# Attention softmax: sink folded into the score block as an extra column, negated scores with a running minimum, and a reordered slot schedule

A Trainium2 kernel in raw Bass, reviewed for correctness before it was run.

## The reference

~~~python
import jax, jax.numpy as jnp
from jax import lax
import numpy as np
D_MODEL = 1024
BATCH = 1
SEQ = 2048
DEPTH = 2
DEC_BATCH = 1
DEC_SEQ = 32
PAST_LEN = 1024
CHUNK = 64
N_HEADS = 16
HEAD_DIM = 64
N_KV_HEADS = 4
GQA_GROUP = N_HEADS // N_KV_HEADS
ATTN_WIDTH = N_HEADS * HEAD_DIM
KV_WIDTH = N_KV_HEADS * HEAD_DIM
WINDOW = 128
WINDOW_CHUNKS = WINDOW // CHUNK
POOL_WIDTH = D_MODEL
POOL_WINDOWS = (2, 4, 8, 16)
N_POOL_GROUPS = len(POOL_WINDOWS)
POOL_GROUP_WIDTH = POOL_WIDTH // N_POOL_GROUPS
POOL_HIST = max(POOL_WINDOWS) - 1
N_POOL_LAYERS = (DEPTH + 1) // 2
N_ATTN_LAYERS = DEPTH // 2
NORM_EPS = 1e-6
MASK_VALUE = -1e30
kernel_name = "chunk_streaming_pool_swa_hybrid_step"
def rms_norm(x, g):
    xf = x.astype(jnp.float32)
    y = xf * lax.rsqrt(jnp.mean(xf * xf, axis=-1, keepdims=True) + NORM_EPS)
    return (y * g.astype(jnp.float32)).astype(x.dtype)
def alibi_slopes():
    h = jnp.arange(1, N_HEADS + 1, dtype=jnp.float32)
    return jnp.exp2(-8.0 * h / N_HEADS)
def modulation(c, w, b):
    m = jnp.einsum('bd,de->be', jax.nn.silu(c), w) + b
    return jnp.split(m, 3, axis=-1)
def multiscale_pool(u, hist, hist_pos):
    B, T, E = u.shape
    u_ext = jnp.concatenate([hist.astype(u.dtype), u], axis=1)
    valid = jnp.concatenate([(hist_pos >= 0).astype(jnp.float32), jnp.ones((T,), jnp.float32)])
    cs = jnp.concatenate([jnp.zeros((B, 1, E), jnp.float32), jnp.cumsum(u_ext.astype(jnp.float32), axis=1)], axis=1)
    cv = jnp.concatenate([jnp.zeros((1,), jnp.float32), jnp.cumsum(valid)])
    uf = u.astype(jnp.float32)
    outs = []
    for g, w in enumerate(POOL_WINDOWS):
        sl = slice(g * POOL_GROUP_WIDTH, (g + 1) * POOL_GROUP_WIDTH)
        lo = POOL_HIST + 1 - w
        s = cs[:, POOL_HIST + 1:, sl] - cs[:, lo:lo + T, sl]
        n = cv[POOL_HIST + 1:] - cv[lo:lo + T]
        outs.append(s / n[None, :, None] - uf[..., sl])
    return jnp.stack(outs, axis=2), u_ext[:, -POOL_HIST:]
def pool_mixer(h, hist, hist_pos, w_in, w_grp, scale, w_out):
    B, T, _ = h.shape
    u, gate = jnp.split(h @ w_in, 2, axis=-1)
    pooled, new_hist = multiscale_pool(u, hist, hist_pos)
    z = jnp.einsum('btgc,gcd->btgd', pooled, w_grp.astype(jnp.float32)).reshape(B, T, POOL_WIDTH)
    z = z * scale.astype(jnp.float32)
    y = (z.astype(h.dtype) * jax.nn.silu(gate)) @ w_out
    return y, new_hist
def qkv_gate(h, w_in):
    B, T, _ = h.shape
    p = h @ w_in
    q, k, v, gate = jnp.split(p, [ATTN_WIDTH, ATTN_WIDTH + KV_WIDTH, ATTN_WIDTH + 2 * KV_WIDTH], axis=-1)
    return (q.reshape(B, T, N_KV_HEADS, GQA_GROUP, HEAD_DIM),
            k.reshape(B, T, N_KV_HEADS, HEAD_DIM),
            v.reshape(B, T, N_KV_HEADS, HEAD_DIM), gate)
def band_attend(q, k, v, qpos, kpos, sinks):
    s = jnp.einsum('bnqkgd,bnskd->bnkgqs', q.astype(jnp.float32), k.astype(jnp.float32)) * (HEAD_DIM ** -0.5)
    slopes = alibi_slopes().reshape(N_KV_HEADS, GQA_GROUP)
    dist = jnp.abs(qpos[:, :, None] - kpos[:, None, :]).astype(jnp.float32)
    qc = qpos[:, :, None] // CHUNK
    kc = kpos[:, None, :] // CHUNK
    allowed = (kpos[:, None, :] >= 0) & (kc <= qc) & (kc >= qc - WINDOW_CHUNKS)
    s = s - slopes[None, None, :, :, None, None] * dist[None, :, None, None]
    s = jnp.where(allowed[None, :, None, None], s, MASK_VALUE)
    sink = sinks.astype(jnp.float32).reshape(N_KV_HEADS, GQA_GROUP)[None, None, :, :, None]
    m = jnp.maximum(jnp.max(s, axis=-1), sink)
    p = jnp.exp(s - m[..., None])
    denom = jnp.sum(p, axis=-1) + jnp.exp(sink - m)
    return jnp.einsum('bnkgqs,bnskd->bnqkgd', p / denom[..., None], v.astype(jnp.float32))
def attn_prompt(h, w_in, sinks, w_out):
    B, T, _ = h.shape
    NC = T // CHUNK
    q, k, v, gate = qkv_gate(h, w_in)
    pad = WINDOW_CHUNKS * CHUNK
    def band(a):
        ap = jnp.pad(a, ((0, 0), (pad, 0), (0, 0), (0, 0))).reshape(B, NC + WINDOW_CHUNKS, CHUNK, N_KV_HEADS, HEAD_DIM)
        return jnp.concatenate([ap[:, j:j + NC] for j in range(WINDOW_CHUNKS + 1)], axis=2)
    qb = q.reshape(B, NC, CHUNK, N_KV_HEADS, GQA_GROUP, HEAD_DIM)
    qpos = jnp.arange(T, dtype=jnp.int32).reshape(NC, CHUNK)
    kpos = jnp.concatenate([qpos + (j - WINDOW_CHUNKS) * CHUNK for j in range(WINDOW_CHUNKS + 1)], axis=1)
    o = band_attend(qb, band(k), band(v), qpos, kpos, sinks).reshape(B, T, ATTN_WIDTH)
    y = (o.astype(h.dtype) * jax.nn.silu(gate)) @ w_out
    return y, k[:, -WINDOW:], v[:, -WINDOW:]
def attn_sample(h, k_cache, v_cache, w_in, sinks, w_out):
    B, T, _ = h.shape
    L = k_cache.shape[1]
    q, k, v, gate = qkv_gate(h, w_in)
    k_all = jnp.concatenate([k_cache.astype(k.dtype), k], axis=1)
    v_all = jnp.concatenate([v_cache.astype(v.dtype), v], axis=1)
    qpos = PAST_LEN + jnp.arange(T, dtype=jnp.int32)
    kpos = jnp.concatenate([PAST_LEN - L + jnp.arange(L, dtype=jnp.int32), qpos])
    o = band_attend(q[:, None], k_all[:, None], v_all[:, None], qpos[None], kpos[None], sinks)
    o = o[:, 0].reshape(B, T, ATTN_WIDTH)
    y = (o.astype(h.dtype) * jax.nn.silu(gate)) @ w_out
    return y, k_all[:, -L:], v_all[:, -L:]
def setup_inputs(seed: int = 0) -> dict:
    key = jax.random.key(seed)
    ks = jax.random.split(key, 18)
    nrm = jax.random.normal
    f32 = jnp.float32
    return {
        "x_prompt": nrm(ks[0], (BATCH, SEQ, D_MODEL), f32),
        "x_sample": nrm(ks[1], (DEC_BATCH, DEC_SEQ, D_MODEL), f32),
        "c_prompt": nrm(ks[2], (BATCH, D_MODEL), f32),
        "c_sample": nrm(ks[3], (DEC_BATCH, D_MODEL), f32),
        "cache_pool": nrm(ks[4], (N_POOL_LAYERS, DEC_BATCH, POOL_HIST, POOL_WIDTH), f32),
        "cache_k": nrm(ks[5], (N_ATTN_LAYERS, DEC_BATCH, min(WINDOW, PAST_LEN), N_KV_HEADS, HEAD_DIM), f32),
        "cache_v": nrm(ks[6], (N_ATTN_LAYERS, DEC_BATCH, min(WINDOW, PAST_LEN), N_KV_HEADS, HEAD_DIM), f32),
        "norm_g": 1.0 + 0.1 * nrm(ks[7], (DEPTH, D_MODEL), f32),
        "ada_w": 0.5 * D_MODEL ** -0.5 * nrm(ks[8], (DEPTH, D_MODEL, 3 * D_MODEL), f32),
        "ada_b": 0.02 * nrm(ks[9], (DEPTH, 3 * D_MODEL), f32),
        "pool_w_in": D_MODEL ** -0.5 * nrm(ks[10], (N_POOL_LAYERS, D_MODEL, 2 * POOL_WIDTH), f32),
        "pool_w_grp": POOL_GROUP_WIDTH ** -0.5 * nrm(ks[11], (N_POOL_LAYERS, N_POOL_GROUPS, POOL_GROUP_WIDTH, POOL_GROUP_WIDTH), f32),
        "pool_scale": 1.0 + 0.1 * nrm(ks[12], (N_POOL_LAYERS, POOL_WIDTH), f32),
        "pool_w_out": POOL_WIDTH ** -0.5 * nrm(ks[13], (N_POOL_LAYERS, POOL_WIDTH, D_MODEL), f32),
        "attn_w_in": D_MODEL ** -0.5 * nrm(ks[14], (N_ATTN_LAYERS, D_MODEL, 2 * ATTN_WIDTH + 2 * KV_WIDTH), f32),
        "attn_sinks": nrm(ks[15], (N_ATTN_LAYERS, N_HEADS), f32),
        "attn_w_out": ATTN_WIDTH ** -0.5 * nrm(ks[16], (N_ATTN_LAYERS, ATTN_WIDTH, D_MODEL), f32),
        "final_g": 1.0 + 0.1 * nrm(ks[17], (D_MODEL,), f32),
    }
def reference(x_prompt, x_sample, c_prompt, c_sample, cache_pool, cache_k, cache_v,
              norm_g, ada_w, ada_b, pool_w_in, pool_w_grp, pool_scale, pool_w_out,
              attn_w_in, attn_sinks, attn_w_out, final_g):
    def trunk(x, c, sample):
        B = x.shape[0]
        pool_states, k_states, v_states = [], [], []
        for i in range(DEPTH):
            j = i // 2
            shift, scale, gate = modulation(c, ada_w[i], ada_b[i])
            h = rms_norm(x, norm_g[i]) * (1 + scale[:, None]) + shift[:, None]
            if i % 2 == 0:
                if sample:
                    hist = cache_pool[j]
                    hist_pos = PAST_LEN - POOL_HIST + jnp.arange(POOL_HIST, dtype=jnp.int32)
                else:
                    hist = jnp.zeros((B, POOL_HIST, POOL_WIDTH), h.dtype)
                    hist_pos = jnp.arange(POOL_HIST, dtype=jnp.int32) - POOL_HIST
                y, st = pool_mixer(h, hist, hist_pos, pool_w_in[j], pool_w_grp[j], pool_scale[j], pool_w_out[j])
                pool_states.append(st)
            else:
                if sample:
                    y, kw, vw = attn_sample(h, cache_k[j], cache_v[j], attn_w_in[j], attn_sinks[j], attn_w_out[j])
                else:
                    y, kw, vw = attn_prompt(h, attn_w_in[j], attn_sinks[j], attn_w_out[j])
                k_states.append(kw)
                v_states.append(vw)
            x = x + gate[:, None] * y
        return rms_norm(x, final_g), jnp.stack(pool_states), jnp.stack(k_states), jnp.stack(v_states)
    y_prompt, pool_p, k_p, v_p = trunk(x_prompt, c_prompt, False)
    y_sample, pool_s, k_s, v_s = trunk(x_sample, c_sample, True)
    return (y_prompt, y_sample, pool_p, k_p, v_p, pool_s, k_s, v_s)
_drawn_inputs = setup_inputs
def setup_inputs(seed=0):
    import zlib
    import numpy as np
    out = dict(_drawn_inputs(seed))
    spreads = {}
    factors = {'cache_pool': 2.731, 'pool_scale': 3.215, 'attn_sinks': 8.0}
    for name, (base, spread) in spreads.items():
        noise = np.random.default_rng([zlib.crc32(name.encode()), seed]).standard_normal(out[name].shape)
        drawn = base * np.exp(spread * noise) if base else spread * noise
        out[name] = __import__('jax').numpy.asarray(drawn.astype(out[name].dtype))
    for name, factor in factors.items():
        out[name] = (out[name] * factor).astype(out[name].dtype)
    return out
~~~

## The kernel before

This version passed the check below.

Parts that the change does not touch are left out, as marked.

~~~python
from contextlib import ExitStack
import concourse.bass as bass
from concourse import mybir
F32 = mybir.dt.float32
F32R = mybir.dt.float32r
I32 = mybir.dt.int32
ALU = mybir.AluOpType
ACT = mybir.ActivationFunctionType
AX_X = mybir.AxisListType.X
P = 128
D_MODEL = 1024
KT = D_MODEL // P
SEQ = 2048
PART = 512
PARTS = SEQ // PART
SAMPLE = 32
COLS = PART + SAMPLE
TILES = PART // P
GROUPS = 4
WINDOWS = (2, 4, 8, 16)
HIST = 16
HEADS = 16
HEAD_DIM = 64
WINDOW = 128
EPS = 1e-6
BIG = 1e33
RING = 4
AHEAD = 2
LANDING = 4
SHIFT = 2
LOWEST = -3e38
U_PROMPT = 2 * HIST
U_SAMPLE = U_PROMPT + PART + 2 * HIST
U_COLS = U_SAMPLE + SAMPLE
S_COLS = HIST + PART + HIST + SAMPLE
K_CACHE = WINDOW + PART
K_NEW = K_CACHE + WINDOW
K_COLS = K_NEW + SAMPLE
R_ADA_B, R_NORM, R_FINAL, R_POOL, R_C, R_ALL = 0, 48, 64, 72, 80, 96
def slope(h):
    return 2.0 ** (-8.0 * (h + 1) / HEADS)
def spans(c0, w):
    out = []
# ... lines 44 to 49 left out
class Schedule:
# ... lines 51 to 97 left out
    def part(self, p):
# ... lines 99 to 184 left out
        def out_units(name, layer, plan):
            late, order = [], []
            def finish(u, k0):
                s.append(("U", u, k0, KT))
                s.append(("E1", u))
# ... lines 190 to 225 left out
        queue, to_norm = [None, None, None], []
        def item(g, hp, tiles):
            a = len(self.items)
            self.items.append(dict(a=a, p=p, g=g, hp=hp, tiles=tiles, sample=tiles == (4,)))
            return a
        def slot(a, evacs=(), before=(), after=()):
            first, second = [e for e in evacs if e[0] == "E1"], [e for e in evacs if e[0] == "E2"]
            out = list(before)
            if a is not None:
                early_bias = p > 0 and (self.items[a]["g"], self.items[a]["hp"]) == (0, 0)
                if self.items[a]["tiles"][0] == 0 and not early_bias:
                    out.append(("BI", p, self.items[a]["g"], self.items[a]["hp"]))
                out.append(("S", a))
            c, b = queue[0], queue[1]
            out += [("PV", c)] if c is not None else []
            out += first + to_norm + second
            out += [("OG", c)] if c is not None else []
            out += [("TR", b), ("PH", b)] if b is not None else []
            out += [("SM", a)] if a is not None else []
            out += [("split",)]
            out += [("YH", c)] if c is not None else []
            out += [("EX", a)] if a is not None else []
            out += [("PLO", b)] if b is not None else []
            out += [("YL", c)] if c is not None else []
            to_norm[:] = [("SR", a)] if a is not None else []
            out += list(after)
            queue.append(a)
            queue.pop(0)
            return out
        def rest(us, kinds_):
            for u in us:
                s.append(("U", u, 0, KT))
                norm[0] += 1
                if norm[0] in (1, 3):
# ... lines 260 to 352 left out
def trunk_kernel(nc, I, O):
    sched = Schedule()
    tiles, units, items, steps = sched.tiles, sched.units, sched.items, sched.steps
    with ExitStack() as ctx:
        def sb(name, shape, dt=F32):
            return ctx.enter_context(nc.sbuf_tensor(name, shape, dt))
        def ps(name, shape):
            return ctx.enter_context(nc.psum_tensor(name, shape, F32))
        def sem(name):
            return ctx.enter_context(nc.semaphore(name))
        x_res = sb("x_res", [P, KT, COLS])
        h_all_hi = sb("h_all_hi", [P, KT, SHIFT + COLS], F32R)
        h_all_lo = sb("h_all_lo", [P, KT, SHIFT + COLS], F32R)
        y_hi, y_lo = sb("y_hi", [P, KT, COLS], F32R), sb("y_lo", [P, KT, COLS], F32R)
        w_hi, w_lo = sb("w_hi", [P, RING, KT * P], F32R), sb("w_lo", [P, RING, KT * P], F32R)
        w_raw = sb("w_raw", [P, 2, KT * P])
        x_in = sb("x_in", [P, 2, D_MODEL])
        work = sb("work", [P, 2, 4 * 256])
        pt_hi, pt_lo = sb("pt_hi", [P, 1024], F32R), sb("pt_lo", [P, 1024], F32R)
        q_st = sb("q_st", [P, 4, COLS], F32R)
        kv_t = sb("kv_t", [P, WINDOW + COLS])
        k_hi, k_lo = sb("k_hi", [P, 2, K_COLS], F32R), sb("k_lo", [P, 2, K_COLS], F32R)
        v_st = sb("v_st", [P, 2, TILES + 3, P], F32R)
        silu_g = sb("silu_g", [P, 2, COLS])
        rstd_b = sb("rstd_b", [P, COLS])
        acc = sb("acc", [P, COLS])
        sq = sb("sq", [P, COLS])
        bias = sb("bias", [P, 4, 2 * WINDOW])
        dist = sb("dist", [P, 2 * WINDOW])
        kv_keep = sb("kv_keep", [P, GROUPS, WINDOW])
# ... lines 383 to 386 left out
        ident, ones = sb("ident", [P, P]), sb("ones", [P, P])
        prm_rows, prm = sb("prm_rows", [P, P]), sb("prm", [P, R_ALL])
        c_t, c_s = sb("c_t", [P, 16]), sb("c_s", [P, 16])
        mod = sb("mod", [P, 2, 3 * KT, 2])
        gain = sb("gain", [P, 2, KT, 2])
        wb = sb("wb", [P, 2 * KT + 5 * GROUPS, 2])
        half_ps = sb("half_ps", [P, KT])
        inv_n = sb("inv_n", [P, GROUPS, HIST])
        ramp = sb("ramp", [P, HIST])
        head16 = sb("head16", [P, HIST])
        ss, var, rstd, power = sb("ss", [P, 5]), sb("var", [P, 5]), sb("rstd", [P, 5]), sb("power", [P, 5])
        sinks, neg_sink = sb("sinks", [P, HEADS]), sb("neg_sink", [P, HEADS])
        row_max, neg_max = sb("row_max", [P, 2, 4]), sb("neg_max", [P, 2, 4])
        row_sum, sink_arg, sink_exp = sb("row_sum", [P, 2, 4]), sb("sink_arg", [P, 2, 4]), sb("sink_exp", [P, 2, 4])
        denom, recip = sb("denom", [P, 2, 4]), sb("recip", [P, 2, 4])
        flat = work[:, :, :].rearrange("p a b -> p (a b)")
        u_rows = [flat[:, i * U_COLS:(i + 1) * U_COLS] for i in range(2)]
        win = flat[:, 2 * U_COLS:2 * U_COLS + S_COLS]
        diag = flat[:, 0:5 * P].rearrange("p (t c) -> p t c", t=5)
        h_hi, h_lo = h_all_hi[:, :, SHIFT:], h_all_lo[:, :, SHIFT:]
        og = acc[:, 0:256]
        bias_flat = bias[:, :, :].rearrange("p a b -> p (a b)")
        hist_rows, mod_rows = bias_flat[0:HIST - 1, :], bias_flat[0:2, :]
        out_rows = [work[:, 0, :], work[:, 1, :], silu_g[:, :, :].rearrange("p a b -> p (a b)")[:, 0:D_MODEL], bias_flat]
        offsets = kv_t[:, 0:2 * WINDOW]
        landing = [w_raw[:, 0, :], w_raw[:, 1, :], work[:, 0, :], work[:, 1, :], x_in[:, 0, :], x_in[:, 1, :]]
        c_pairs = c_s[:, :].rearrange("p (v k) -> p k v", v=2)
        h_half = sq[0:HEAD_DIM, 0:PART]
        ps_u = [ps(f"ps_u{i}", [P, 512]) for i in range(3)]
        ps_s, ps_t, ps_o = ps("ps_s", [P, 2, 512]), ps("ps_t", [P, 2, 512]), ps("ps_o", [P, 512])
        s_flat = ps_s[:, :, :].rearrange("p a b -> p (a b)")
        t_flat = ps_t[:, :, :].rearrange("p a b -> p (a b)")
        mod_bank = {0: (ps_u[0][:, :], ps_u[1][:, :]), 1: (ps_u[2][:, :], ps_o[:, :])}
        for m in range(2, 6):
            mod_bank[m] = (ps_s[:, 0, :], ps_s[:, 1, :])
        mod_turn = [ps_u[0] if m == 0 else ps_o for m in range(6)]
        const_loaded = sem("const_loaded")
        pool_const, dve_const = sem("pool_const"), sem("dve_const")
# ... lines 425 to 435 left out
            sem("ssum_done"), sem("var_ready"), sem("rstd_ready"), sem("diag_ready"), sem("rstd_spread"), sem("rb_ready"))
        unit_done, scaled, biased, tanh_ready, gate_ready = (
            sem("unit_done"), sem("scaled"), sem("biased"), sem("tanh_ready"), sem("gate_ready"))
        pooled_ready, pooled_hi, pooled_lo = sem("pooled_ready"), sem("pooled_hi"), sem("pooled_lo")
        y_ready, yz_hi, yz_lo = sem("y_ready"), sem("yz_hi"), sem("yz_lo")
        x_new, sq_ready, acc_ready, x_scaled = sem("x_new"), sem("sq_ready"), sem("acc_ready"), sem("x_scaled")
        q_hi_ready, q_lo_ready = sem("q_hi_ready"), sem("q_lo_ready")
        k_prev, k_hi_half, k_lo_half, k_hi_ready, k_lo_ready = (
            sem("k_prev"), sem("k_hi_half"), sem("k_lo_half"), sem("k_hi_ready"), sem("k_lo_ready"))
        v_turned, v_hi_ready, v_lo_ready, kv_nat = (
            sem("v_turned"), sem("v_hi_ready"), sem("v_lo_ready"), sem("kv_nat"))
        bias_ready = sem("bias_ready")
        s_ready, max_ready, exp_ready, sink_ready, recip_ready, norm_ready = (
            sem("s_ready"), sem("max_ready"), sem("exp_ready"), sem("sink_ready"), sem("recip_ready"), sem("norm_ready"))
        p_turned, pt_hi_ready, pt_lo_ready, pv_done = (
            sem("p_turned"), sem("pt_hi_ready"), sem("pt_lo_ready"), sem("pv_done"))
        half_ready, og_ready, yo_hi, yo_lo = sem("half_ready"), sem("og_ready"), sem("yo_hi"), sem("yo_lo")
        state_turned, state_nat = sem("state_turned"), sem("state_nat")
        out_turned, out_act, out_dve = sem("out_turned"), sem("out_act"), sem("out_dve")
        nat_stored, cache_copied = sem("nat_stored"), sem("cache_copied")
        y_stored = [sem(f"y_stored{i}") for i in range(4)]
        dve_chain, act_chain = sem("dve_chain"), sem("act_chain")
        def tile_used(eng, j):
            eng.wait_ge(unit_done, sched.last_unit[j] + 1)
        first = sched.first
        mod_at = {m: i + 1 for i, m in enumerate(sched.mods)}
# ... lines 462 to 523 left out
        def _(sp):
            def load_tile(j):
# ... lines 526 to 530 left out
                else:
                    sp.wait_ge(ada_done, first - LANDING + j + 1)
                s = raw_loaded[j % 2]
                if t[0] == "pin":
# ... lines 535 to 544 left out
                else:
                    src = I["attn_w_in"][0].rearrange("(k p) n -> p k n", p=P)
                    for half, at in enumerate((1024, 1280)):
                        sp.dma_start(dst[:, :, half * 64:half * 64 + 64],
                                     src[:, :, at + 64 * t[1]:at + 64 * t[1] + 64]).then_inc(s, 16)
            def load_ada(i):
                l, what = sched.mods[i // KT]
# ... lines 552 to 631 left out
        def _(pe):
# ... lines 633 to 652 left out
            for st in steps:
# ... lines 654 to 779 left out
                elif kind == "PS":
# ... lines 781 to 783 left out
                    src = u_last if p == 0 else u_keep
                    nc.tensor.transpose(ps_o[:, 0:P], src[:, :, :].rearrange("p k c -> p (k c)"), ident[:, :]).then_inc(state_turned, 1)
                elif kind == "VT":
                    _, p, g = st
# ... lines 788 to 799 left out
                elif kind == "S":
# ... lines 801 to 809 left out
                    for at, t, e, k0 in item_blocks(it):
# ... lines 811 to 817 left out
                        last = nc.tensor.matmul(out, q, k_lo[:, d, kc], start=False, stop=True)
                    last.then_inc(s_ready, 1)
                elif kind == "TR":
                    it = items[st[1]]
                    a = it["a"]
                    claim("t", (pt_lo_ready, a + 1))
                    pe.wait_ge(norm_ready, a + 1)
                    for at, t, e, k0 in item_blocks(it):
                        if it["sample"]:
                            r = slice(P - SAMPLE, P)
                            for kt in range(2):
                                o = (2 * kt + e) * SAMPLE
                                src = work[r, a % 2, at * 256 + kt * SAMPLE:at * 256 + kt * SAMPLE + P]
                                last = nc.tensor.transpose(t_flat[:, o:o + SAMPLE], src, ident[r, r])
                        else:
                            for kt in range(k0 // P, 2):
                                o = (4 * (at // 2) + 2 * kt + e) * P
                                last = nc.tensor.transpose(t_flat[:, o:o + P], work[:, a % 2, at * 256 + kt * P:at * 256 + (kt + 1) * P],
                                                           ident[:, :])
                    last.then_inc(p_turned, 1)
                elif kind == "PV":
                    it = items[st[1]]
                    a, p, g, d = it["a"], it["p"], it["g"], it["g"] % 2
                    claim("o", (og_ready, a + 1))
                    pe.wait_ge(pt_hi_ready, a + 1)
                    pe.wait_ge(pt_lo_ready, a + 1)
                    pe.wait_ge(v_hi_ready, GROUPS * p + g + 1)
                    pe.wait_ge(v_lo_ready, GROUPS * p + g + 1)
                    if it["sample"]:
                        r = slice(P - SAMPLE, P)
# ... lines 848 to 878 left out
        def _(dve):
            n_chain = [0]
            def link(ins):
                n_chain[0] += 1
                ins.then_inc(dve_chain, 1)
                dve.wait_ge(dve_chain, n_chain[0])
            V = nc.vector
# ... lines 886 to 903 left out
            link(V.scalar_tensor_tensor(out=c_s[:, :], in0=c_t[:, :], scalar=1.0, in1=prm[:, R_C:R_C + 16], op0=ALU.add, op1=ALU.mult))
            V.tensor_scalar(c_s[:, :], c_s[:, :], 0.5, None, ALU.mult).then_inc(c_ready, 1)
            link(V.tensor_scalar(half_ps[:, :], prm[:, R_POOL:R_POOL + KT], 0.5, None, ALU.mult))
            for st in steps:
                kind = st[0]
                if kind == "HC":
                    dve.wait_ge(const_loaded, 4 * 16)
                    link(V.tensor_scalar(neg_sink[:, :], sinks[:, :], -1.0, None, ALU.mult))
                    dve.wait_ge(prm_turned, 2)
                    V.tensor_copy(u_cache[:, :, 1:HIST], s_flat[:, 0:KT * HIST].rearrange("p (k c) -> p k c", k=KT)[:, :, 0:HIST - 1]).then_inc(prm_ready, 1)
                elif kind == "MT":
                    m = st[1]
# ... lines 916 to 921 left out
                    if what == 1:
                        link(add)
                        add = V.scalar_tensor_tensor(out=gain[:, l], in0=mod[:, l, ns, :], scalar=1.0,
                                                     in1=prm[:, R_NORM + KT * l:R_NORM + KT * (l + 1)].unsqueeze(2).to_broadcast([P, KT, 2]),
                                                     op0=ALU.add, op1=ALU.mult)
                    add.then_inc(mod_ready, 1)
                    dve.wait_ge(mod_ready, m + 1)
                elif kind == "SH":
# ... lines 930 to 1034 left out
                elif kind == "PL":
# ... lines 1036 to 1065 left out
                    V.scalar_tensor_tensor(out=sq[:, first:PART], in0=win[:, HIST + first:HIST + PART], scalar=1.0 / wdw,
                                           in1=row[:, U_PROMPT + first:U_PROMPT + PART], op0=ALU.mult, op1=ALU.subtract).then_inc(pooled_ready, 1)
                    dve.wait_ge(pooled_ready, n + 1)
                    dve.wait_ge(pooled_hi, n + 1)
                    V.tensor_tensor(q_st[:, 2 + i, 0:cols(p)], sq[:, 0:cols(p)], q_st[:, i, 0:cols(p)].bitcast(F32),
                                    ALU.subtract).then_inc(pooled_lo, 1)
                elif kind == "KS":
                    _, p, g = st
# ... lines 1074 to 1080 left out
                    if p:
                        link(V.tensor_copy(kv_t[:, 0:WINDOW], kv_keep[:, g, :]))
                    V.tensor_copy(kv_keep[:, g, :], kv_t[:, PART:PART + WINDOW]).then_inc(k_prev, 1)
                    dve.wait_ge(k_prev, n)
                    dve.wait_ge(k_hi_half, n)
# ... lines 1086 to 1091 left out
                elif kind == "VT":
# ... lines 1093 to 1104 left out
                    if p in (0, PARTS - 1):
# ... lines 1106 to 1108 left out
                        rows, b = (r, 5) if p == 0 else (slice(0, P), TILES)
                        V.tensor_copy(nat[rows, :], src[rows, b, :]).then_inc(kv_nat, 1)
                        dve.wait_ge(kv_nat, g + 1 + (4 if p else 0))
                    V.tensor_tensor(v_st[:, d, a:TILES + 1, 64:128], src[:, 0:m, 64:128],
                                    v_st[:, d, a:TILES + 1, 0:64].bitcast(F32), ALU.subtract).then_inc(v_lo_ready, 1)
                    dve.wait_ge(v_lo_ready, n)
                    a, e = (0, K_CACHE) if p else (WINDOW, K_COLS)
                    V.tensor_copy(k_lo[64:128, d, a:e], k_lo[0:64, d, a:e].bitcast(F32)).then_inc(k_lo_ready, 1)
                elif kind == "SM":
                    it = items[st[1]]
                    a, g, hp = it["a"], it["g"], it["hp"]
                    d = a % 2
                    nb = 2 * len(it["tiles"])
                    r = slice(P - SAMPLE, P) if it["sample"] else slice(0, P)
                    dve.wait_ge(s_ready, a + 1)
                    dve.wait_ge(bias_ready, 8 * it["p"] + 2 * g + hp + 1)
                    if a >= 2:
                        dve.wait_ge(p_turned, a - 1)
                    for at, t, e, k0 in item_blocks(it):
                        if it["sample"]:
                            out, src = work[r, d, at * 256:at * 256 + WINDOW + SAMPLE], s_flat[r, at * 256:at * 256 + WINDOW + SAMPLE]
                            b = bias[r, 2 * hp + e, 2 * WINDOW - WINDOW - SAMPLE:2 * WINDOW]
                        else:
                            out, src = work[:, d, at * 256 + k0:at * 256 + 256], s_flat[:, at * 256 + k0:at * 256 + 256]
                            b = bias[:, 2 * hp + e, k0:256]
                        last = V.tensor_tensor_reduce(out=out, in0=src, in1=b, scale=HEAD_DIM ** -0.5, scalar=LOWEST, op0=ALU.add,
                                                      op1=ALU.max, accum_out=row_max[r, d, at:at + 1])
                    link(last)
                    h0 = 4 * g + 2 * hp
                    nt = nb // 2
                    m2 = lambda x: x[r, d, 0:nb].rearrange("p (t e) -> p t e", e=2)
                    ns = neg_sink[r, h0:h0 + 2].unsqueeze(1).to_broadcast([r.stop - r.start, nt, 2])
                    link(V.scalar_tensor_tensor(out=m2(neg_max), in0=m2(row_max), scalar=-1.0, in1=ns, op0=ALU.mult, op1=ALU.min))
                    V.tensor_tensor(m2(sink_arg), m2(neg_max), ns, ALU.subtract).then_inc(max_ready, 1)
                elif kind == "SR":
                    it = items[st[1]]
                    a, d = it["a"], it["a"] % 2
                    nb = 2 * len(it["tiles"])
                    r = slice(P - SAMPLE, P) if it["sample"] else slice(0, P)
                    dve.wait_ge(sink_ready, a + 1)
                    link(V.tensor_tensor(denom[r, d, 0:nb], row_sum[r, d, 0:nb], sink_exp[r, d, 0:nb], ALU.add))
                    V.reciprocal(recip[r, d, 0:nb], denom[r, d, 0:nb]).then_inc(recip_ready, 1)
                elif kind == "PLO":
                    it = items[st[1]]
                    a = it["a"]
                    dve.wait_ge(pt_hi_ready, a + 1)
                    o, e = span_of(it)
                    V.tensor_tensor(pt_lo[:, o:e], t_flat[:, o:e], pt_hi[:, o:e].bitcast(F32), ALU.subtract).then_inc(pt_lo_ready, 1)
                elif kind == "OG":
                    it = items[st[1]]
                    a, p, g, hp = it["a"], it["p"], it["g"], it["hp"]
                    n = 64 if it["sample"] else 512
                    dve.wait_ge(half_ready, a + 1)
                    link(V.tensor_tensor(ps_o[0:64, 0:n], ps_o[0:64, 0:n], h_half[:, 0:n], ALU.add))
# ... lines 1163 to 1177 left out
                elif kind == "FO":
                    _, p, t = st
                    if t % 2 == 1:
# ... lines 1181 to 1186 left out
                        if n % 4 == 3:
                            dve.wait_ge(max_ready, sum(1 for x in items if x["p"] <= p))
                            if p + 1 < PARTS:
                                dve.wait_ge(x_squared, xt_at[(p + 1, 1)] + 1)
                        V.tensor_scalar(out_rows[n % 4], t_flat, rstd[:, t:t + 1], None, ALU.mult).then_inc(out_dve, 1)
        @block.scalar
        def _(act):
            A = nc.scalar.activation
            act.wait_ge(prm_turned, 1)
            A(prm[:, :], t_flat[:, 0:R_ALL], ACT.Copy).then_inc(prm_ready, 1)
            act.wait_ge(prm_ready, 1)
            A(c_t[:, :], prm[:, R_C:R_C + 16], ACT.Tanh, scale=0.5).then_inc(c_tanh, 1)
            for st in steps:
                kind = st[0]
                if kind == "W":
                    j = st[1]
                    act.wait_ge(raw_loaded[j % 2], loads[j])
                    if j >= RING:
                        tile_used(act, j - RING)
                    A(w_hi[:, j % RING, 0:width[j]], w_raw[:, j % 2, 0:width[j]], ACT.Copy).then_inc(w_hi_ready, 1)
                elif kind == "MR":
                    m = st[1]
# ... lines 1209 to 1229 left out
                elif kind == "XS":
# ... lines 1231 to 1236 left out
                    if p and t == 0:
                        act.wait_ge(var_ready, norms(p - 1, 0))
                        act.wait_ge(max_ready, sum(1 for x in items if x["p"] < p))
                        rows_stored(act, 3, ft_at[(p - 1, 0)])
                    if p == 0 or t > 1:
# ... lines 1242 to 1244 left out
                    junk = bias_flat if p and t < 2 else x_in[r0:P, n % 2, :]
                    A(junk, x_in[r0:P, n % 2, :], ACT.Square, accum_out=ss[r0:P, t:t + 1]).then_inc(x_squared, 1)
                elif kind == "HS":
                    _, p, k = st
# ... lines 1249 to 1264 left out
                elif kind == "E1":
# ... lines 1266 to 1268 left out
                    if k in ("u", "gate", "kv", "q", "agate"):
# ... lines 1270 to 1293 left out
                        if k in ("gate", "agate"):
# ... lines 1295 to 1303 left out
                            else:
                                act.wait_ge(y_ready, sum(1 for x in units if x["kind"] == "z" and x["p"] <= p))
                                before = [x["a"] for x in items if x["hp"] == u["i"] and (x["p"], x["g"]) < (p, u["g"])]
                                if before:
                                    act.wait_ge(og_ready, before[-1] + 1)
                            A(silu_g[:, u["i"], c0:c0 + w], bank[:, 0:w], ACT.Tanh, scale=0.5).then_inc(tanh_ready, 1)
                        elif k == "q":
                            act.wait_ge(biased, u["nth_proj"])
                            before = [x["a"] for x in items if x["hp"] == u["i"] and (x["p"], x["g"]) < (p, u["g"])]
                            if before:
                                act.wait_ge(s_ready, before[-1] + 1)
                            for e in range(2):
                                last = A(q_st[0:64, 2 * u["i"] + e, c0:c0 + w], bank[64 * e:64 * e + 64, 0:w], ACT.Copy)
                            last.then_inc(q_hi_ready, 1)
                    elif k == "z":
                        act.wait_ge(y_ready, u["nth_z"])
                        A(y_hi[:, u["n"], c0:c0 + w], acc[:, c0:c0 + w], ACT.Copy).then_inc(yz_hi, 1)
                    else:
                        l, n = u["layer"], u["n"]
                        if u["b"] == len(sched.blocks(p)) - 1:
# ... lines 1324 to 1340 left out
                            else:
                                act.wait_ge(sq_ready, i + 1)
                                A(x_res[:, n, 0:cols(p)], x_res[:, n, 0:cols(p)], ACT.Copy,
                                  scale=prm[:, R_FINAL + n:R_FINAL + n + 1]).then_inc(x_scaled, 1)
                elif kind == "PL":
                    _, p, g, i = st
                    n = 8 * p + 2 * g + i
                    act.wait_ge(pooled_ready, n + 1)
                    A(q_st[:, i, 0:cols(p)], sq[:, 0:cols(p)], ACT.Copy).then_inc(pooled_hi, 1)
                elif kind == "PS":
                    p = st[1]
                    act.wait_ge(state_turned, 1 if p == 0 else 2)
                    nat_free(act, ("state", p))
                    A(nat[:, :], ps_o[:, 0:P], ACT.Copy).then_inc(state_nat, 1)
                elif kind == "KS":
                    _, p, g = st
# ... lines 1357 to 1359 left out
                    if before:
                        act.wait_ge(s_ready, before[-1] + 1)
                    a = 0 if p else WINDOW
                    last = A(k_hi[0:64, d, a:K_CACHE], kv_t[0:64, a:K_CACHE], ACT.Copy)
# ... lines 1364 to 1366 left out
                elif kind == "VT":
# ... lines 1368 to 1380 left out
                        A(v_st[:, d, TILES + 1, 0:64], kv_cache[:, g, 64:128], ACT.Copy)
                        last = A(k_hi[0:64, d, K_CACHE:K_NEW], src[0:64, 4, :], ACT.Copy)
                    last.then_inc(v_hi_ready, 1)
                    act.wait_ge(v_hi_ready, n)
                    act.wait_ge(k_hi_half, n)
                    a, e = (0, K_CACHE) if p else (WINDOW, K_COLS)
                    A(k_hi[64:128, d, a:e], k_hi[0:64, d, a:e].bitcast(F32), ACT.Copy).then_inc(k_hi_ready, 1)
                elif kind == "EX":
                    it = items[st[1]]
                    a, d = it["a"], it["a"] % 2
                    r = slice(P - SAMPLE, P) if it["sample"] else slice(0, P)
                    nb = 2 * len(it["tiles"])
                    act.wait_ge(max_ready, a + 1)
                    if a >= 2:
                        act.wait_ge(recip_ready, a - 1)
                    for at, t, e, k0 in item_blocks(it):
                        x = work[r, d, at * 256 + k0:at * 256 + (WINDOW + SAMPLE if it["sample"] else 256)]
                        A(x, x, ACT.Exp, bias=neg_max[r, d, at:at + 1], accum_out=row_sum[r, d, at:at + 1])
                    A(sink_exp[r, d, 0:nb], sink_arg[r, d, 0:nb], ACT.Exp).then_inc(sink_ready, 1)
                elif kind == "PH":
                    it = items[st[1]]
                    a = it["a"]
                    act.wait_ge(p_turned, a + 1)
                    if a:
                        act.wait_ge(pv_done, a)
                    o, e = span_of(it)
                    A(pt_hi[:, o:e], t_flat[:, o:e], ACT.Copy).then_inc(pt_hi_ready, 1)
                elif kind == "OG":
                    it = items[st[1]]
                    a, p = it["a"], it["p"]
                    n = 64 if it["sample"] else 512
# ... lines 1412 to 1414 left out
                    act.wait_ge(ssum_done, 2 * p + 1)
                    A(h_half[:, 0:n], ps_o[64:128, 0:n], ACT.Copy).then_inc(half_ready, 1)
                elif kind == "YH":
                    it = items[st[1]]
# ... lines 1419 to 1421 left out
                    nt = len(it["tiles"])
                    A(y_hi[:, 2 * it["g"] + it["hp"], tok:tok + nt * q], og[:, 0:nt * q], ACT.Copy).then_inc(yo_hi, 1)
                elif kind == "FO":
                    _, p, t = st
                    if t % 2 == 0:
# ... lines 1427 to 1432 left out
                        if n % 4 == 3:
                            act.wait_ge(max_ready, sum(1 for x in items if x["p"] <= p))
                            if p + 1 < PARTS:
                                act.wait_ge(x_squared, xt_at[(p + 1, 1)] + 1)
                        A(out_rows[n % 4], s_flat, ACT.Copy, scale=rstd[:, t:t + 1]).then_inc(out_act, 1)
        @block.gpsimd
        def _(pool):
            G = nc.gpsimd
            G.memset(ident[:, :], 0.0).then_inc(pool_const, 1)
            pool.wait_ge(pool_const, 1)
            G.affine_select(out=ident[:, :], in_=ident[:, :], compare_op=ALU.not_equal, fill=1.0, base=0,
                            pattern=[[-1, P]], channel_multiplier=1).then_inc(pool_const, 1)
            G.iota(offsets.bitcast(I32), pattern=[[1, 2 * WINDOW]], base=-WINDOW, channel_multiplier=-1).then_inc(pool_const, 1)
            pool.wait_ge(dve_const, 2)
            split, biases, lows = 0, 0, 0
            for st in steps:
                kind = st[0]
                if kind == "W":
                    j = st[1]
                    split = j + 1
                    pool.wait_ge(w_hi_ready, j + 1)
                    pool.wait_ge(raw_loaded[j % 2], loads[j])
                    G.tensor_tensor(w_lo[:, j % RING, 0:width[j]], w_raw[:, j % 2, 0:width[j]],
                                    w_hi[:, j % RING, 0:width[j]].bitcast(F32), ALU.subtract).then_inc(w_lo_ready, 1)
                elif kind == "NA":
                    _, p, r = st
                    nt = TILES + (p == 0)
                    pool.wait_ge(var_ready, norms(p, r))
                    if p and r == 0:
                        f = ft_at[(p - 1, TILES - 1 + (p == 1))]
                        pool.wait_ge(out_act, sum(1 for x in ft[:f + 1] if x[2] % 2 == 0))
                        pool.wait_ge(out_dve, sum(1 for x in ft[:f + 1] if x[2] % 2 == 1))
                    if r:
                        pool.wait_ge(diag_ready, 2 * p + r)
                    G.tensor_tensor(rstd[:, 0:nt], var[:, 0:nt], power[:, 0:nt], ALU.pow).then_inc(rstd_ready, 1)
                elif kind == "E1" and units[st[1]]["kind"] == "out":
                    u = units[st[1]]
                    p, n = u["p"], u["n"]
                    if u["b"] == len(sched.blocks(p)) - 1 and n < KT - 1:
                        pool.wait_ge(sq_ready, 16 * p + 8 * u["layer"] + n + 1)
                        w = cols(p)
                        if n:
                            pool.wait_ge(acc_ready, (2 * p + u["layer"]) * (KT - 1) + n)
                            G.tensor_tensor(acc[:, 0:w], acc[:, 0:w], sq[:, 0:w], ALU.add).then_inc(acc_ready, 1)
                        else:
                            if u["layer"] == 1 or p:
                                pool.wait_ge(ssum_done, 2 * p + u["layer"])
                            G.tensor_copy(acc[:, 0:w], sq[:, 0:w]).then_inc(acc_ready, 1)
                elif kind == "BI":
                    _, p, g, hp = st
                    before = [x["a"] for x in items if x["hp"] == hp and (x["p"], x["g"]) < (p, g)]
                    pool.wait_ge(mod_turned, len(sched.mods))
                    pool.wait_ge(x_squared, xt_at[(p, TILES - 1)] + 1)
                    rows_stored(pool, 3, ft_at[(p, 0)])
                    if before:
                        pool.wait_ge(max_ready, before[-1] + 1)
                    for e in range(2):
                        last = G.tensor_scalar(bias[:, 2 * hp + e, :], dist[:, :], -slope(4 * g + 2 * hp + e) * HEAD_DIM ** 0.5, 0.0,
# ... lines 1491 to 1493 left out
                elif kind == "YL":
                    it = items[st[1]]
                    a, g, hp = it["a"], it["g"], it["hp"]
                    tok, q = (PART, SAMPLE) if it["sample"] else (it["tiles"][0] * P, P)
                    nt = len(it["tiles"])
                    pool.wait_ge(og_ready, a + 1)
                    pool.wait_ge(yo_hi, a + 1)
                    yt = 2 * g + hp
                    G.tensor_tensor(y_lo[:, yt, tok:tok + nt * q], og[:, 0:nt * q], y_hi[:, yt, tok:tok + nt * q].bitcast(F32),
                                    ALU.subtract).then_inc(yo_lo, 1)
                    lows = a + 1
                elif kind == "SR":
                    it = items[st[1]]
                    a, d = it["a"], it["a"] % 2
                    pool.wait_ge(recip_ready, a + 1)
                    pool.wait_ge(sink_ready, a + 1)
                    r = slice(P - SAMPLE, P) if it["sample"] else slice(0, P)
                    if it["sample"]:
                        pool.wait_ge(w_lo_ready, split)
                        pool.wait_ge(norm_ready, a)
                        pool.wait_ge(bias_ready, biases)
                        if lows:
                            pool.wait_ge(yo_lo, lows)
                    for n, t in enumerate(it["tiles"]):
                        k0, w = (WINDOW, WINDOW) if (it["p"] == 0 and t == 0) else (0, 256)
                        if it["sample"]:
                            w = WINDOW + SAMPLE
                        x = work[r, d, n * 512:n * 512 + 512].rearrange("p (e c) -> p e c", e=2)[:, :, k0:k0 + w]
                        last = G.tensor_tensor(x, x, recip[r, d, 2 * n:2 * n + 2].unsqueeze(2).to_broadcast([r.stop - r.start, 2, w]), ALU.mult)
                    last.then_inc(norm_ready, 1)
                    if it["sample"]:
                        pool.wait_ge(norm_ready, a + 1)
_INS = ['x_prompt', 'x_sample', 'c_prompt', 'c_sample', 'cache_pool', 'cache_k', 'cache_v', 'norm_g', 'ada_w', 'ada_b',
        'pool_w_in', 'pool_w_grp', 'pool_scale', 'pool_w_out', 'attn_w_in', 'attn_sinks', 'attn_w_out', 'final_g']
_KV = (1, 1, WINDOW, 4, HEAD_DIM)
_OUTS = [(1, SEQ, D_MODEL), (1, SAMPLE, D_MODEL), (1, 1, HIST - 1, D_MODEL), _KV, _KV, (1, 1, HIST - 1, D_MODEL), _KV, _KV]
def kernel(**inputs):
    import numpy as _np
    import concourse.bacc as _bacc
    from concourse.bass_utils import run_bass_kernel_spmd as _run
    nc = _bacc.Bacc("TRN2", target_bir_lowering=False, num_devices=1)
    arrays, ins = {}, {}
    for name in _INS:
        a = _np.ascontiguousarray(inputs[name])
        arrays[f"in_{name}_dram"] = a
        ins[name] = nc.dram_tensor(f"in_{name}_dram", a.shape, mybir.dt.from_np(a.dtype), kind="ExternalInput").ap()
    outs = [nc.dram_tensor(f"out_{i}_dram", shape, F32, kind="ExternalOutput").ap() for i, shape in enumerate(_OUTS)]
# ... lines 1541 to 1544 left out
~~~

## The change

The change shortens the softmax chain of each attention item. Scores are stored negated, so a single `tensor_tensor_reduce` seeded with `neg_sink` gives the negative maximum directly. The sink is placed in a spare column after each block, so the `Exp` accumulator already returns the full denominator, and the separate sink-argument, sink-exponential and denominator-add instructions disappear. `SM` and `EX` are also moved earlier in the slot so that the exponential starts sooner.

~~~diff
--- before.py
+++ after.py
@@ -27,9 +27,9 @@
 RING = 4
 AHEAD = 2
 LANDING = 4
 SHIFT = 2
-LOWEST = -3e38
+BLOCK = 260
 U_PROMPT = 2 * HIST
 U_SAMPLE = U_PROMPT + PART + 2 * HIST
 U_COLS = U_SAMPLE + SAMPLE
 S_COLS = HIST + PART + HIST + SAMPLE
@@ -237,15 +237,16 @@
                     out.append(("BI", p, self.items[a]["g"], self.items[a]["hp"]))
                 out.append(("S", a))
             c, b = queue[0], queue[1]
             out += [("PV", c)] if c is not None else []
-            out += first + to_norm + second
+            out += first + to_norm
+            out += [("SM", a)] if a is not None else []
             out += [("OG", c)] if c is not None else []
+            out += [("EX", a)] if a is not None else []
+            out += second
             out += [("TR", b), ("PH", b)] if b is not None else []
-            out += [("SM", a)] if a is not None else []
             out += [("split",)]
             out += [("YH", c)] if c is not None else []
-            out += [("EX", a)] if a is not None else []
             out += [("PLO", b)] if b is not None else []
             out += [("YL", c)] if c is not None else []
             to_norm[:] = [("SR", a)] if a is not None else []
             out += list(after)
@@ -366,9 +367,9 @@
         y_hi, y_lo = sb("y_hi", [P, KT, COLS], F32R), sb("y_lo", [P, KT, COLS], F32R)
         w_hi, w_lo = sb("w_hi", [P, RING, KT * P], F32R), sb("w_lo", [P, RING, KT * P], F32R)
         w_raw = sb("w_raw", [P, 2, KT * P])
         x_in = sb("x_in", [P, 2, D_MODEL])
-        work = sb("work", [P, 2, 4 * 256])
+        work = sb("work", [P, 2, 4 * BLOCK])
         pt_hi, pt_lo = sb("pt_hi", [P, 1024], F32R), sb("pt_lo", [P, 1024], F32R)
         q_st = sb("q_st", [P, 4, COLS], F32R)
         kv_t = sb("kv_t", [P, WINDOW + COLS])
         k_hi, k_lo = sb("k_hi", [P, 2, K_COLS], F32R), sb("k_lo", [P, 2, K_COLS], F32R)
@@ -395,22 +396,20 @@
         ramp = sb("ramp", [P, HIST])
         head16 = sb("head16", [P, HIST])
         ss, var, rstd, power = sb("ss", [P, 5]), sb("var", [P, 5]), sb("rstd", [P, 5]), sb("power", [P, 5])
         sinks, neg_sink = sb("sinks", [P, HEADS]), sb("neg_sink", [P, HEADS])
-        row_max, neg_max = sb("row_max", [P, 2, 4]), sb("neg_max", [P, 2, 4])
-        row_sum, sink_arg, sink_exp = sb("row_sum", [P, 2, 4]), sb("sink_arg", [P, 2, 4]), sb("sink_exp", [P, 2, 4])
-        denom, recip = sb("denom", [P, 2, 4]), sb("recip", [P, 2, 4])
+        neg_max, row_sum, recip = sb("neg_max", [P, 2, 4]), sb("row_sum", [P, 2, 4]), sb("recip", [P, 2, 4])
         flat = work[:, :, :].rearrange("p a b -> p (a b)")
         u_rows = [flat[:, i * U_COLS:(i + 1) * U_COLS] for i in range(2)]
         win = flat[:, 2 * U_COLS:2 * U_COLS + S_COLS]
         diag = flat[:, 0:5 * P].rearrange("p (t c) -> p t c", t=5)
         h_hi, h_lo = h_all_hi[:, :, SHIFT:], h_all_lo[:, :, SHIFT:]
         og = acc[:, 0:256]
         bias_flat = bias[:, :, :].rearrange("p a b -> p (a b)")
         hist_rows, mod_rows = bias_flat[0:HIST - 1, :], bias_flat[0:2, :]
-        out_rows = [work[:, 0, :], work[:, 1, :], silu_g[:, :, :].rearrange("p a b -> p (a b)")[:, 0:D_MODEL], bias_flat]
+        out_rows = [work[:, 0, 0:D_MODEL], work[:, 1, 0:D_MODEL], silu_g[:, :, :].rearrange("p a b -> p (a b)")[:, 0:D_MODEL], bias_flat]
         offsets = kv_t[:, 0:2 * WINDOW]
-        landing = [w_raw[:, 0, :], w_raw[:, 1, :], work[:, 0, :], work[:, 1, :], x_in[:, 0, :], x_in[:, 1, :]]
+        landing = [w_raw[:, 0, :], w_raw[:, 1, :], work[:, 0, 0:D_MODEL], work[:, 1, 0:D_MODEL], x_in[:, 0, :], x_in[:, 1, :]]
         c_pairs = c_s[:, :].rearrange("p (v k) -> p k v", v=2)
         h_half = sq[0:HEAD_DIM, 0:PART]
         ps_u = [ps(f"ps_u{i}", [P, 512]) for i in range(3)]
         ps_s, ps_t, ps_o = ps("ps_s", [P, 2, 512]), ps("ps_t", [P, 2, 512]), ps("ps_o", [P, 512])
@@ -444,10 +443,10 @@
             sem("k_prev"), sem("k_hi_half"), sem("k_lo_half"), sem("k_hi_ready"), sem("k_lo_ready"))
         v_turned, v_hi_ready, v_lo_ready, kv_nat = (
             sem("v_turned"), sem("v_hi_ready"), sem("v_lo_ready"), sem("kv_nat"))
         bias_ready = sem("bias_ready")
-        s_ready, max_ready, exp_ready, sink_ready, recip_ready, norm_ready = (
-            sem("s_ready"), sem("max_ready"), sem("exp_ready"), sem("sink_ready"), sem("recip_ready"), sem("norm_ready"))
+        s_ready, max_ready, exp_ready, sink_put, recip_ready, norm_ready = (
+            sem("s_ready"), sem("max_ready"), sem("exp_ready"), sem("sink_put"), sem("recip_ready"), sem("norm_ready"))
         p_turned, pt_hi_ready, pt_lo_ready, pv_done = (
             sem("p_turned"), sem("pt_hi_ready"), sem("pt_lo_ready"), sem("pv_done"))
         half_ready, og_ready, yo_hi, yo_lo = sem("half_ready"), sem("og_ready"), sem("yo_hi"), sem("yo_lo")
         state_turned, state_nat = sem("state_turned"), sem("state_nat")
@@ -826,14 +825,14 @@
                         if it["sample"]:
                             r = slice(P - SAMPLE, P)
                             for kt in range(2):
                                 o = (2 * kt + e) * SAMPLE
-                                src = work[r, a % 2, at * 256 + kt * SAMPLE:at * 256 + kt * SAMPLE + P]
+                                src = work[r, a % 2, at * BLOCK + kt * SAMPLE:at * BLOCK + kt * SAMPLE + P]
                                 last = nc.tensor.transpose(t_flat[:, o:o + SAMPLE], src, ident[r, r])
                         else:
                             for kt in range(k0 // P, 2):
                                 o = (4 * (at // 2) + 2 * kt + e) * P
-                                last = nc.tensor.transpose(t_flat[:, o:o + P], work[:, a % 2, at * 256 + kt * P:at * 256 + (kt + 1) * P],
+                                last = nc.tensor.transpose(t_flat[:, o:o + P], work[:, a % 2, at * BLOCK + kt * P:at * BLOCK + (kt + 1) * P],
                                                            ident[:, :])
                     last.then_inc(p_turned, 1)
                 elif kind == "PV":
                     it = items[st[1]]
@@ -1125,30 +1124,24 @@
                     if a >= 2:
                         dve.wait_ge(p_turned, a - 1)
                     for at, t, e, k0 in item_blocks(it):
                         if it["sample"]:
-                            out, src = work[r, d, at * 256:at * 256 + WINDOW + SAMPLE], s_flat[r, at * 256:at * 256 + WINDOW + SAMPLE]
+                            out, src = work[r, d, at * BLOCK:at * BLOCK + WINDOW + SAMPLE], s_flat[r, at * 256:at * 256 + WINDOW + SAMPLE]
                             b = bias[r, 2 * hp + e, 2 * WINDOW - WINDOW - SAMPLE:2 * WINDOW]
                         else:
-                            out, src = work[:, d, at * 256 + k0:at * 256 + 256], s_flat[:, at * 256 + k0:at * 256 + 256]
+                            out, src = work[:, d, at * BLOCK + k0:at * BLOCK + 256], s_flat[:, at * 256 + k0:at * 256 + 256]
                             b = bias[:, 2 * hp + e, k0:256]
-                        last = V.tensor_tensor_reduce(out=out, in0=src, in1=b, scale=HEAD_DIM ** -0.5, scalar=LOWEST, op0=ALU.add,
-                                                      op1=ALU.max, accum_out=row_max[r, d, at:at + 1])
-                    link(last)
-                    h0 = 4 * g + 2 * hp
-                    nt = nb // 2
-                    m2 = lambda x: x[r, d, 0:nb].rearrange("p (t e) -> p t e", e=2)
-                    ns = neg_sink[r, h0:h0 + 2].unsqueeze(1).to_broadcast([r.stop - r.start, nt, 2])
-                    link(V.scalar_tensor_tensor(out=m2(neg_max), in0=m2(row_max), scalar=-1.0, in1=ns, op0=ALU.mult, op1=ALU.min))
-                    V.tensor_tensor(m2(sink_arg), m2(neg_max), ns, ALU.subtract).then_inc(max_ready, 1)
+                        h = 4 * g + 2 * hp + e
+                        last = V.tensor_tensor_reduce(out=out, in0=src, in1=b, scale=-HEAD_DIM ** -0.5, scalar=neg_sink[r, h:h + 1],
+                                                      op0=ALU.add, op1=ALU.min, accum_out=neg_max[r, d, at:at + 1])
+                    last.then_inc(max_ready, 1)
                 elif kind == "SR":
                     it = items[st[1]]
                     a, d = it["a"], it["a"] % 2
                     nb = 2 * len(it["tiles"])
                     r = slice(P - SAMPLE, P) if it["sample"] else slice(0, P)
-                    dve.wait_ge(sink_ready, a + 1)
-                    link(V.tensor_tensor(denom[r, d, 0:nb], row_sum[r, d, 0:nb], sink_exp[r, d, 0:nb], ALU.add))
-                    V.reciprocal(recip[r, d, 0:nb], denom[r, d, 0:nb]).then_inc(recip_ready, 1)
+                    dve.wait_ge(exp_ready, a + 1)
+                    V.reciprocal(recip[r, d, 0:nb], row_sum[r, d, 0:nb]).then_inc(recip_ready, 1)
                 elif kind == "PLO":
                     it = items[st[1]]
                     a = it["a"]
                     dve.wait_ge(pt_hi_ready, a + 1)
@@ -1389,15 +1382,20 @@
                     it = items[st[1]]
                     a, d = it["a"], it["a"] % 2
                     r = slice(P - SAMPLE, P) if it["sample"] else slice(0, P)
                     nb = 2 * len(it["tiles"])
+                    end = WINDOW + SAMPLE if it["sample"] else 256
+                    h0 = 4 * it["g"] + 2 * it["hp"]
+                    put = work[r, d, 0:nb * BLOCK].rearrange("p (t e c) -> p t e c", e=2, c=BLOCK)[:, :, :, end]
+                    A(put, neg_sink[r, h0:h0 + 2].unsqueeze(1).to_broadcast([r.stop - r.start, nb // 2, 2]), ACT.Copy).then_inc(sink_put, 1)
+                    act.wait_ge(sink_put, a + 1)
                     act.wait_ge(max_ready, a + 1)
                     if a >= 2:
                         act.wait_ge(recip_ready, a - 1)
                     for at, t, e, k0 in item_blocks(it):
-                        x = work[r, d, at * 256 + k0:at * 256 + (WINDOW + SAMPLE if it["sample"] else 256)]
-                        A(x, x, ACT.Exp, bias=neg_max[r, d, at:at + 1], accum_out=row_sum[r, d, at:at + 1])
-                    A(sink_exp[r, d, 0:nb], sink_arg[r, d, 0:nb], ACT.Exp).then_inc(sink_ready, 1)
+                        x = work[r, d, at * BLOCK + k0:at * BLOCK + end + 1]
+                        last = A(x, x, ACT.Exp, bias=neg_max[r, d, at:at + 1], scale=-1.0, accum_out=row_sum[r, d, at:at + 1])
+                    last.then_inc(exp_ready, 1)
                 elif kind == "PH":
                     it = items[st[1]]
                     a = it["a"]
                     act.wait_ge(p_turned, a + 1)
@@ -1505,9 +1503,9 @@
                 elif kind == "SR":
                     it = items[st[1]]
                     a, d = it["a"], it["a"] % 2
                     pool.wait_ge(recip_ready, a + 1)
-                    pool.wait_ge(sink_ready, a + 1)
+                    pool.wait_ge(exp_ready, a + 1)
                     r = slice(P - SAMPLE, P) if it["sample"] else slice(0, P)
                     if it["sample"]:
                         pool.wait_ge(w_lo_ready, split)
                         pool.wait_ge(norm_ready, a)
@@ -1517,9 +1515,9 @@
                     for n, t in enumerate(it["tiles"]):
                         k0, w = (WINDOW, WINDOW) if (it["p"] == 0 and t == 0) else (0, 256)
                         if it["sample"]:
                             w = WINDOW + SAMPLE
-                        x = work[r, d, n * 512:n * 512 + 512].rearrange("p (e c) -> p e c", e=2)[:, :, k0:k0 + w]
+                        x = work[r, d, 2 * n * BLOCK:2 * (n + 1) * BLOCK].rearrange("p (e c) -> p e c", e=2)[:, :, k0:k0 + w]
                         last = G.tensor_tensor(x, x, recip[r, d, 2 * n:2 * n + 2].unsqueeze(2).to_broadcast([r.stop - r.start, 2, w]), ALU.mult)
                     last.then_inc(norm_ready, 1)
                     if it["sample"]:
                         pool.wait_ge(norm_ready, a + 1)
~~~

## The check

The check is the build for the chip, then a run in the instruction-level simulator with its race detector on. The run must end, and the outputs must be finite and agree with the reference within bounds. The ways it can end:

A. it passes
B. a data race: two accesses to the same memory (SBUF, PSUM or DRAM) that nothing orders, a PSUM bank conflict among them
C. a semaphore race: a wait that different increments can meet, or an increment or clear that is not ordered with a wait and can change what the wait sees
D. deadlock or hang: instructions wait on each other for ever, whether the build finds the cycle, the simulator stops, or the run times out
E. NaN or inf turns up in an output or on the way
F. wrong values: finite, but they differ from the reference by more than the check allows
G. a read of memory that was never written or still holds another tile's data, or an access out of bounds
H. the build refuses the kernel: no space, an operand or instruction that the hardware rules do not allow, or a check of the builder such as low-precision accumulation
I. the chip stops the program with an error

## The review, before the run

**Numerics.** `SM` stores -(s+b)/8, and the minimum seeded with `neg_sink` is -max(sink, max s). `EX` uses `scale=-1.0` and `bias=neg_max`, which gives exp(s-m). The extra column holds -sink and becomes exp(sink-m), so `row_sum` is the whole denominator. Masked entries become large positive values, and their exponentials are 0. This is safe.

**Space and shapes.** `work` grows by 2·4·4·4 = 128 bytes per partition. The four removed [P, 2, 4] tensors free 128 bytes. `flat` is 2080 wide, and `win` ends at 1216+576 = 1792. `out_rows` and `landing` are cut to `0:D_MODEL`. Pool and PE offsets all moved to `BLOCK`, while PSUM offsets rightly stay at 256. A pointer `scalar` on the reduce is an operand form not seen before.

**Deadlock.** In slot a, with no empty slot in between, `queue` gives c = a-3 and b = a-2. `SM(a)` now precedes `TR(a-2)` in the list but waits `p_turned >= a-1`, which is that very TR. PE runs S(a), PV(a-3), TR(a-2). These need `pt_hi`, `pt_lo` and the norm from slot a-1, and none needs DVE or ACT work placed after `SM(a)`. The inversion costs a stall, not a cycle.

`E2` now follows `OG(c)`. A gate evacuated in the same slot as its first consumer would leave DVE waiting in `OG(c)` for its own later `E2`. The placement code is left out, so some doubt stays here.

**Small tensors.**
- `neg_max[d]`: `SM(a)` waits for TR(a-2), which follows the norm and so EX(a-2). Safe.
- `row_sum[d]`: `EX` waits `recip_ready >= a-1` before writing it. Safe.
- `sink_put` and `exp_ready`: one increment per item against a+1. Safe.

**The sink column, normal items.** `end` is 256. SM writes up to column 255, the norm writes up to 255, and TR reads 0..255. Only ACT touches column 256. EX(a-2) reaches put(a) through `exp_ready`, DVE SR(a-2), SM(a-1), `max_ready` and EX(a-1). Safe. For the first item of a part, the earlier `diag` and `u_rows` uses are ordered through the projections that ACT has already evacuated.

**The sink column, sample items.** Here `end = WINDOW + SAMPLE` = 160 and `r` is partitions 96..127. The put therefore writes columns 160 and 420 of `work[96:128, d]`. Column 160 of block 0 and column 160 of block 1 are ordinary score columns of a normal item in the same half.

That half last belonged to item a-2. A sample item needs its bias from `BI`, which is issued only for `tiles[0] == 0`, so at least one normal item precedes it. Under any natural order of (0,1), (2,3), (4,), some sample item has a normal item at a-2. Its TR reads columns 128..255 on all 128 partitions even when k0 = 128. Its Pool norm writes the same columns in place.

What orders the put after those two? The put stands before `act.wait_ge(max_ready, a + 1)`, and that wait was the path through `SM` to `p_turned`. The other path was PH(a-2), with `act.wait_ge(p_turned, a + 1)`. It used to precede EX(a) on ACT, and the reordering moved it after.

In slot a, ACT before the put has only E1 and OG(a-3). OG(a-3) follows PV(a-3), which PE issues before TR(a-2). SM(a-1), seen through EX(a-1), proves only TR(a-3). `recip_ready >= a-1` comes after the put, and it proves only that the reciprocal exists, not that the norm or transpose finished.

So ACT's write at column 160 is unordered against Pool's `tensor_tensor` for SR(a-2) and against PE's transpose read in TR(a-2). Both touch the same bytes. If the put lands first, the probabilities of item a-2 are also corrupted. Moving the put after the `max_ready` wait would close it.

The least trusted place is this put, `A(put, neg_sink[...], ACT.Copy)`, ahead of any wait on the previous owner of `work[d]`.

Chances: A 7%, B 78%, C 1%, D 3%, E 2%, F 4%, G 1%, H 3%, I 1%.

Forecast: B

## The result

The version failed with a data race.

~~~text
RaceCondition: Single-core race (core 0)
WRITE(work) without proper synchronization with prior op READ(work) which is PE instruction #2889, but this WRITE is only synchronized with PE instructions through #2888.
Prior Instruction I-6089 :  PE Matmult wait:S[norm_ready]>=22 out=[dt.float32@ps_t_set+256:[[1024, 128], [1, 128]]] in=[dt.float32@ident_set:[[128, 128], [1, 128]], dt.float32@work_set+1168:[[2080, 128], [1, 128]]] start_tensor_calc=True stop_tensor_calc=True is_transpose=True tile_size=(128, 128) tile_position=(0, 0) 
Current Instruction I-21198 : ACT Activation out=[dt.float32@work_set+200880:[[2080, 32], [260, 2]]] in=[dt.float32@neg_sink_set+1550:[[16, 32], [1, 2]], 0, 1, 0] func=ActivationFunctionType.Copy  update:S[sink_put]++1
~~~

## The repair

A later version passed the same check. Against the failing version:

~~~diff
--- before.py
+++ after.py
@@ -1379,18 +1379,20 @@
                     a, e = (0, K_CACHE) if p else (WINDOW, K_COLS)
                     A(k_hi[64:128, d, a:e], k_hi[0:64, d, a:e].bitcast(F32), ACT.Copy).then_inc(k_hi_ready, 1)
                 elif kind == "EX":
                     it = items[st[1]]
                     a, d = it["a"], it["a"] % 2
                     r = slice(P - SAMPLE, P) if it["sample"] else slice(0, P)
                     nb = 2 * len(it["tiles"])
                     end = WINDOW + SAMPLE if it["sample"] else 256
                     h0 = 4 * it["g"] + 2 * it["hp"]
+                    if a >= 2:
+                        act.wait_ge(p_turned, a - 1)
                     put = work[r, d, 0:nb * BLOCK].rearrange("p (t e c) -> p t e c", e=2, c=BLOCK)[:, :, :, end]
                     A(put, neg_sink[r, h0:h0 + 2].unsqueeze(1).to_broadcast([r.stop - r.start, nb // 2, 2]), ACT.Copy).then_inc(sink_put, 1)
                     act.wait_ge(sink_put, a + 1)
                     act.wait_ge(max_ready, a + 1)
                     if a >= 2:
                         act.wait_ge(recip_ready, a - 1)
                     for at, t, e, k0 in item_blocks(it):
                         x = work[r, d, at * BLOCK + k0:at * BLOCK + end + 1]
                         last = A(x, x, ACT.Exp, bias=neg_max[r, d, at:at + 1], scale=-1.0, accum_out=row_sum[r, d, at:at + 1])
~~~

## Why

**The fault.** Item a stores its scores in half `a % 2` of `work`, so item a reuses the half of item a-2. The change adds a new ACT write to that half at the start of `EX`:

`A(put, neg_sink[r, h0:h0 + 2]...., ACT.Copy).then_inc(sink_put, 1)`

It stands before `act.wait_ge(max_ready, a + 1)`, which is the first wait in `EX` that reaches back to TR(a-2), item a-2's last read of that half.

**What the message says.**
- The read starts at element 1168 of rows of 2080. The second half starts at 4·260 = 1040, and 1168 - 1040 = 128. So the read is columns 128..255 of block 0, half 1.
- It waits for `norm_ready` at 22, and `TR` waits for a+1, so this is TR of item 21. Its first transpose has kt = 1, which means k0 = 128: a normal item holding tile 0 of part 0.
- The write starts at 200880 = 96·2080 + 1200, that is partition 96 and column 160 of half 1. Its two elements are 260 apart, at columns 160 and 420. Column 160 is `WINDOW + SAMPLE`, so the writer is a sample item.
- The source offset 1550 = 96·16 + 14 gives h0 = 14, so g = 3 and hp = 1.
- The writer is in half 1 and later than 21, so it is odd. An item 25 would already know of TR(21), because EX(24) waits for SM(24), which waits for TR(22). So the writer is item 23.

For a normal item `end` is 256, the first column past the block's data. SM, the norm and TR never touch it. For a sample item `end` is 160, which is an ordinary score column of the normal item two before.

**Why nothing orders the two.** In the new slot 23 the attention steps run S(23), PV(20), SR(22), SM(23), OG(20), EX(23), TR(21), PH(21). On ACT, the put comes before PH(21), whose `act.wait_ge(p_turned, a + 1)` would have covered TR(21). SM(23) waits `p_turned >= 22`, but ACT learns of it only through `max_ready`, after the put. `recip_ready` also comes after the put, and proves neither norm nor transpose.

The message agrees: ACT was ordered through PE #2888, and the first transpose of TR(21) is #2889. That #2888 ends PV(20), learned through OG(20), fits the schedule, but the lines that would show it are left out.

Before the change EX followed PH in the slot and made no write before its `max_ready` wait.

**The repair.** Its two added lines put `act.wait_ge(p_turned, a - 1)` before the put when a >= 2. TR(a-2) must then be complete. TR itself waits for `norm_ready` of a-2, so Pool's in-place multiply is complete too. This is a true ordering by completion, so it cures the fault.

It adds no new cycle, because EX already waited for the same event through SM and `max_ready`. Only the put loses its head start.

Nothing else differs. The reordered slot, the folded sink, the negated scores and the 260-wide blocks all stay and pass. Moving the put below the `max_ready` wait should also do (not run).

**Not settled.** If items come in triples, as 21 and 23 suggest, earlier sample items have the same shape. The evidence does not show why the report names item 23. It also does not show whether the Pool multiply of item 21 was unordered as well, since weight units in left-out lines might order it.

## On a chip

It could do harm on a chip. The code places no semaphore between ACT's write and PE's read of the same SBUF bytes, and the Trainium skill's "Trainium Architecture — The Big Picture" says engines run in parallel and unsynchronised access to the same memory is a real hazard. If the put landed after Pool's multiply and before the transpose's read, `-sink` would stand in place of a probability of the earlier item; how often the timing would allow that is not run.

## The review in hindsight

The review chose B and named the write the tool reported. The deciding step was to redo the column arithmetic for sample items and not stop at the normal case, where column 256 is private: "Column 160 of block 0 and column 160 of block 1 are ordinary score columns of a normal item in the same half." It then asked what orders the put. It found both former paths gone: `max_ready` because the put precedes it, and PH because the slot was reordered.

One claim went further than the evidence. The review calls the write unordered "against Pool's `tensor_tensor` for SR(a-2)" as well. It did not examine a possible route from Pool through `w_lo_ready` and `unit_done` to ACT's `E1`, and the message names only the PE read.

Its doubt about `E2` after `OG(c)` is closed by the repair, which keeps that order and passes.

## What to carry to other kernels

When an instruction is added to an engine that shares a rotating buffer, check that it stands after a wait proving the last reader of the buffer's previous use has finished; a wait later in the same step does not help. Moving a step earlier in an engine's order can remove an ordering that came for free from a wait now placed after it. A column that is spare for one shape may hold data of another shape that shares the buffer, so work out its offset for each shape, the short ones included, and check what orders each overlap.
